# A change to a kernel

A Trainium2 kernel in raw Bass. Each change is traced through the code before it is run; then its result is given, and at the end why.

## The inputs

From the reference program:

~~~python
D_MODEL = 1024
BATCH = 1
SEQ = 512
DEPTH = 2
HEAD_DIM = 64
FOX_HEADS = 8
NSA_HEADS = 8
NSA_KV_HEADS = 2
NSA_GROUP = NSA_HEADS // NSA_KV_HEADS
CMP_BLOCK = 32
CMP_STRIDE = 16
CMP_HIDDEN = 4 * HEAD_DIM
SEL_BLOCK = 64
SEL_TOPK = 16
WINDOW = 512
Q_BLOCK = 128
ROPE_THETA = 500000.0
ROPE_DIM = HEAD_DIM // 4
D_FF = 4 * D_MODEL
RMS_EPS = 1e-6
FORGET_BIAS_INIT = 3.0
FORCE_SCORE = 1e6
NEG_BIG = -1e30
FOX_W = FOX_HEADS * HEAD_DIM
NSA_W = NSA_HEADS * HEAD_DIM
KV_W = NSA_KV_HEADS * HEAD_DIM
SPLITS = (FOX_W, FOX_W, FOX_W, FOX_HEADS, NSA_W, 6 * KV_W, 3 * NSA_HEADS, D_MODEL, D_MODEL)
D_IN = sum(SPLITS)
GRID_W = 64
ROPE_THETA_2 = 10000.0
EPS = 1e-6
PLE_DIM = 256
MLA_HEADS = 8
MLA_Q_LORA = 256
MLA_KV_LORA = 128
MLA_NOPE = 64
MLA_ROPE = 32
MLA_V = 64
GLA_HEADS = 4
GLA_DK = 64
GLA_DV = 128
GLA_GATE_RANK = 16
GLA_GATE_NORM = 16.0
GLA_CHUNK = 64
GQA_HEADS = 16
GQA_KV_HEADS = 4
GQA_HEAD_DIM = 64
N_EXPERTS = 16
EC_CAPACITY_FACTOR = 2
EXPERT_FF = 1024
def setup_inputs(seed=0):
    out = dict(first_inputs(seed))
    for name, value in second_inputs(seed + 1).items():
        if name != "x":
            out[name + "_2"] = value
    return out
def setup_inputs(seed=0):
    import zlib
    import numpy as np
    out = dict(_drawn_inputs(seed))
    spreads = {}
    factors = {'norm_mix': 5.205,
     'b_forget': 3.276,
     'cmp_pos': 8.0,
     'cmp_b1': 8.0,
     'cmp_b2': 6.051,
     'norm_mlp': 3.282,
     'mla_q_norm_2': 8.0,
     'mla_kv_norm_2': 8.0,
     'gla_gate_b_fwd_2': 8.0,
     'gla_gate_w_bwd_2': 3.178,
     'gla_gate_b_bwd_2': 8.0,
     'gla_norm_2': 8.0,
     'gqa_q_norm_2': 8.0,
     'gqa_k_norm_2': 8.0,
     'ple_gate_b_2': 8.0}
    for name, (base, spread) in spreads.items():
        noise = np.random.default_rng([zlib.crc32(name.encode()), seed]).standard_normal(out[name].shape)
        drawn = base * np.exp(spread * noise) if base else spread * noise
        out[name] = __import__('jax').numpy.asarray(drawn.astype(out[name].dtype))
    for name, factor in factors.items():
        out[name] = (out[name] * factor).astype(out[name].dtype)
    return out
~~~

## The kernel

This version passes the check below. Parts that the changes do not touch are left out, as marked.

~~~python
from contextlib import ExitStack, contextmanager
import numpy as np
import concourse.bass as bass
from concourse import mybir
F32 = mybir.dt.float32
F32R = mybir.dt.float32r
U32 = mybir.dt.uint32
ALU = mybir.AluOpType
ACT = mybir.ActivationFunctionType
AX = mybir.AxisListType
P = 128
T = 512
TT = T // P
D = 1024
DC = D // P
BANK = 512
NB = 8
RING = 4
SLOT = 2048
SPLITS = 2
EPS = 1e-6
NEG = -1e30
HD = 64
# ... lines 24 to 34 left out
NE = 16
CAP = 2 * T // NE
# ... lines 37 to 43 left out
    def __init__(self, eng, sem, base=0):
        self.eng, self.sem, self.n = eng, sem, base
# ... lines 46 to 65 left out
        self.hi, self.lo = hi, lo
    def __getitem__(self, key):
        return Pair(self.hi[key], self.lo[key])
def pair(nc, ctx, name, shape):
    return Pair(*(ctx.enter_context(nc.sbuf_tensor(f"{name}_{part}", shape, F32R)) for part in ("hi", "lo")))
def products(stationary, moving):
    return [(stationary.hi, moving.hi), (stationary.hi, moving.lo), (stationary.lo, moving.hi)]
class Ring:
    def __init__(self, nc, ctx):
        self.slots = ctx.enter_context(nc.sbuf_tensor("w_ring", [P, RING, SLOT], F32))
        self.sets = [[ctx.enter_context(nc.semaphore(f"w_ready{a}{s}")) for s in range(RING)] for a in range(2)]
        self.now = 0
    def slot(self, t, kc, n=None):
        return self.slots[:, t % RING, 0:kc * n if n else SLOT].rearrange("p (k n) -> p k n", k=kc)
    def prefetch(self, eng, tiles, n=RING):
# ... lines 81 to 83 left out
def W(dram, kc, c0, n, row0=0):
    return dram[row0:row0 + kc * P, c0:c0 + n].rearrange("(k p) n -> p k n", p=P)
def out(rows, cols, mm, a=None, v=None, behind=0):
    return Names(rows=rows, cols=cols, mm=mm, a=a, v=v, behind=behind)
def tile(kc, n, load, outs, fence=False, raw=False):
    return Names(kc=kc, n=n, load=load, outs=outs, fence=fence, raw=raw)
def flips(C, src, dst, n=DC, loads=()):
    return Names(C=C, src=src, dst=dst, n=n, loads=list(loads), rms=None)
def rms_flips(C, x, gain_dram, h, ring, tables):
    gain, st = tables[:, 0:DC], tables[:, DC:DC + 3 * TT].rearrange("p (a t) -> p a t", a=3)
    tm_rows = ring.slots[:, 2:4, :].rearrange("p a (b n) -> p (a b) n", n=D)
    return Names(C=C, src=lambda i, j: tm_rows[:, i, j * P:(j + 1) * P], dst=h, n=DC,
                 loads=[(gain, gain_dram.rearrange("(j p) -> p j", p=P))], rms=Names(x=x, gain=gain, st=st, rows=tm_rows))
def beside(names, sp, pe, act, dve, pool, sp_after=()):
    return Names(names=names, sp=sp, pe=pe, act=act, dve=dve, pool=pool, sp_after=dict(sp_after))
def gemm(nc, label, ps, ring, tiles, pre=0, nxt=(), lead=None, also=(), side=None, banks=NB):
# ... lines 100 to 116 left out
        done_a = [sum(o.a is not None for o in outs[:k + 1]) for k in range(len(outs))]
        done_v = [sum(o.v is not None for o in outs[:k + 1]) for k in range(len(outs))]
# ... lines 119 to 268 left out
def fm(w, acts, c0, rows, ks, **evac):
    return out(rows, T, [m for j, k in enumerate(ks) for m in products(w[:, j, c0:c0 + rows], acts[:, k, :])], **evac)
def tm(w, acts, i, c0, cols, ks, **evac):
    return out(P, cols, [m for j, k in enumerate(ks) for m in products(acts[:, k, i * P:(i + 1) * P], w[:, j, c0:c0 + cols])], **evac)
def to(dst, eng, scale=1.0, func=ACT.Copy):
    if eng == "A":
        return dict(a=lambda e, p, st: e.activation(dst, p, func, scale=scale))
    return dict(v=lambda e, p, st: e.tensor_scalar(dst, p, scale, None, ALU.mult))
# ... lines 277 to 313 left out
def norm_rows(nc, label, C, x, gain_dram, bias_dram, store=None):
    with ExitStack() as ctx:
        rows = ctx.enter_context(nc.sbuf_tensor(f"{label}_rows", [P, 2, D], F32))
        y = ctx.enter_context(nc.sbuf_tensor(f"{label}_y", [P, TT, D], F32))
        st = ctx.enter_context(nc.sbuf_tensor(f"{label}_st", [P, 5, TT], F32))
# ... lines 319 to 321 left out
        with stage(nc, label, "rows_in summed mean squares std rstd centred done stored") as (block, s):
# ... lines 323 to 335 left out
            def _(act):
                def total(i):
# ... lines 338 to 351 left out
            def _(dve):
# ... lines 353 to 357 left out
                for i in range(TT):
# ... lines 359 to 367 left out
                    else:
                        dve.scalar_tensor_tensor(y[:, i, :], x[:, i, :], col(LESS_MEAN, i), rows[:, 0, :], ALU.add, ALU.mult).then_inc(s.centred, 1)
                        dve.wait_ge(s.centred, i + 1)
                        dve.scalar_tensor_tensor(x[:, i, :], y[:, i, :], col(RSTD, i), rows[:, 1, :], ALU.mult, ALU.add).then_inc(s.done, 1)
S_BANK, T_BANK, O_BANK = 0, 4, 6
LAG = 3
def attention(nc, label, ps, C, groups, kind, oT, ring, nxt, cmp=None, scratch=None):
    units = [(g, i) for g in range(len(groups)) for i in range(TT)]
    nu = len(units)
    def keys(i):
        return {"causal": (i + 1) * P, "full": T}[kind]
# ... lines 379 to 388 left out
    pieces = [1 if c and (g == 0 or closes(g - 1)) else 0 for g, c in enumerate(gr.cmp for gr in groups)]
    mixed_by = [sum(TT + p for p in pieces[:g + 1]) for g in range(len(groups))]
    with ExitStack() as ctx:
        def sb(name, shape):
            return ctx.enter_context(nc.sbuf_tensor(f"{label}_{name}", shape, F32))
        sets = 1 if kind == "causal" else 2
        if cmp:
            probs = ring.slots[:, 2:4, :].rearrange("p a (b c n) -> p (a b) c n", b=2, c=2)
        else:
            probs = sb("probs", [P, LAG + 1, 2, T])
        probsT = sb("probsT", [P, sets, 2, TT, T])
# ... lines 400 to 406 stand in the diff
            def landing(g, i):
                n = keys(i)
                src = ps[:, T_BANK:T_BANK + 2, :].rearrange("p b n -> p (b n)")[:, 0:2 * n]
                return probsT[:, g % sets, :, 0:n // P, i * P:(i + 1) * P], src.rearrange("p (a k q) -> p a k q", a=2, q=P)
            def landed(eng, u):
                if on_act(u):
                    eng.wait_ge(s.copied_a, on_act(u))
                if on_dve(u):
                    eng.wait_ge(s.copied_v, on_dve(u))
# ... lines 416 to 419 left out
            def _(pe):
                def scores(u):
                    g, i = units[u]
                    n = keys(i)
                    if u >= 2:
                        pe.wait_ge(s.exped, 2 * (u - 1))
                    banks = [ps[:, S_BANK + 2 * (u % 2) + a, :] for a in range(2)]
# ... lines 427 to 498 left out
            @block.scalar
            def _(act):
                def exponentials(u):
                    g, i = units[u]
                    n = keys(i)
                    act.wait_ge(s.maxed, u + 1)
                    if u > LAG:
                        act.wait_ge(s.flipped, u - LAG)
                    if u >= 8:
# ... lines 508 to 514 stand in the diff
                        return
                    act.wait_ge(s.flipped, u + 1)
                    if g >= sets:
                        act.wait_ge(s.mixed, mixed_by[g - 1] - (TT - 1 - i) if kind == "causal" else mixed_by[g - 2])
                    act.activation(*landing(g, i), ACT.Copy).then_inc(s.copied_a, 1)
                def keep(g):
                    if closes(g):
                        act.wait_ge(s.mixed, mixed_by[g])
                        act.activation(oT.hi[:, groups[g].chunk, :], ps[:, O_BANK, :], ACT.Copy).then_inc(s.o_hi, 1)
                for step in range(nu + LAG + 2 + TT):
                    if cmp and step == 0:
# ... lines 526 to 532 left out
                    if cmp and step == LAG - 1:
                        act.wait_ge(s.c_flipped, 1)
                        act.activation(pcT[:, 0, :], ps[:, T_BANK, :], ACT.Copy).then_inc(s.c_copied, 1)
# ... lines 536 to 538 left out
            def _(pool):
                if cmp:
                    pool.wait_ge(s.c_inverse, 1)
                    shape = [P, 32, 32]
                    v = pc[:, :, :, :, :].rearrange("p a i r n -> p (a i r) n")
                    pool.tensor_tensor(v, v, c_small[:, 1, :].unsqueeze(2).broadcast_to(shape), ALU.mult).then_inc(s.c_normed, 1)
                for u in range(nu):
                    g, i = units[u]
                    n = keys(i)
                    pool.wait_ge(s.inverse, u + 1)
                    for a in range(2):
                        p = probs[:, u % (LAG + 1), a, 0:n]
                        if groups[g].gate:
                            ins = pool.tensor_scalar(p, p, inv[:, u % 8, a:a + 1], groups[g].gate(a, i), ALU.mult, ALU.mult)
                        else:
                            ins = pool.tensor_scalar(p, p, inv[:, u % 8, a:a + 1], None, ALU.mult)
                    ins.then_inc(s.normed, 1)
            @block.vector
            def _(dve):
                def peaks(u):
# ... lines 559 to 565 stand in the diff
                    if u >= 8:
                        dve.wait_ge(s.normed, u - 7)
                    dve.reciprocal(inv[:, u % 8, :], total[:, u % 8, :]).then_inc(s.inverse, 1)
                def take(u):
                    g, i = units[u]
                    if by_act[u]:
                        return
                    dve.wait_ge(s.flipped, u + 1)
                    if g >= sets:
                        dve.wait_ge(s.mixed, mixed_by[g - 1] - (TT - 1 - i) if kind == "causal" else mixed_by[g - 2])
                    dve.tensor_copy(*landing(g, i)).then_inc(s.copied_v, 1)
                def keep(g):
                    if closes(g):
                        c = groups[g].chunk
                        dve.wait_ge(s.o_hi, chunks_done[g])
                        dve.tensor_tensor(oT.lo[:, c, :], ps[:, O_BANK, :], oT.hi[:, c, :].bitcast(F32), ALU.subtract).then_inc(s.o_done, 1)
                v = pc[:, :, :, :, :].rearrange("p a i r n -> p (a i r) n") if cmp else None
                for step in range(nu + LAG + 2 + TT):
                    if cmp and step == 0:
                        dve.tensor_tensor(cmp.sel[:, :, :], C.ident[:, 0:H1].unsqueeze(2).broadcast_to([P, H1, P]),
                                          C.ident[:, LO:LO + H1].unsqueeze(2).broadcast_to([P, H1, P]), ALU.add).then_inc(s.sel_made, 1)
                        dve.wait_ge(s.c_scored, 1)
                        c_ps = ps[:, 6:8, :].rearrange("p a (j n) -> p (a j) n", n=32)
                        dve.tensor_reduce(c_small[:, 0, :], c_ps, AX.X, ALU.max).then_inc(s.c_max, 1)
                        dve.wait_ge(s.c_max, 1)
                        dve.tensor_tensor(v, c_ps, c_small[:, 0, :].unsqueeze(2).broadcast_to([P, 32, 32]), ALU.subtract).then_inc(s.c_less, 1)
# ... lines 592 to 613 left out
def rope(nc, label, ps, chunks, perm):
    with ExitStack() as ctx:
        tmp = ctx.enter_context(nc.sbuf_tensor(f"{label}_tmp", [P, 4, T], F32))
        with stage(nc, label, "swapped sined cosined added") as (block, s):
# ... lines 618 to 631 left out
            def _(dve):
                for n in range(len(chunks) + 1):
                    if n < len(chunks):
                        x, _, sin = chunks[n]
# ... lines 636 to 648 left out
    act_chain.link(act.activation(t, t, ACT.Exp, scale=-1.0))
    act.activation(t, t, ACT.Ln, bias=1.0).then_inc(dve_ready, 1)
# ... lines 651 to 658 left out
def block1_layer(nc, ps, ring, C, x, I, l):
    with ExitStack() as ctx:
        def sb(name, shape, c=ctx):
            return c.enter_context(nc.sbuf_tensor(name, shape, F32))
        w_in = I["w_in"][l]
# ... lines 664 to 666 left out
        with ExitStack() as c2:
            kvc, qa = sb("kvc", [P, 4, T], c2), sb("qa", [P, 4, T], c2)
            kc2, vc2 = kvc[:, 0:2, :], kvc[:, 2:4, :]
            negc = c2.enter_context(nc.sbuf_tensor("negc", [P, T], F32R))
# ... lines 671 to 684 left out
            def both(dst, ahead):
                def part(e, copy, p):
                    n = 0 if e == "A" else 1
                    copy(dst[0:64, n, :], p[64 * n:64 * n + 64])
                    return copy(dst[64:128, n, 0:T - ahead], p[64 * n:64 * n + 64, ahead:T])
                return dict(a=lambda e, p, st: part("A", lambda o, i: e.activation(o, i, ACT.Copy), p),
                            v=lambda e, p, st: part("V", lambda o, i: e.tensor_copy(o, i), p))
# ... lines 692 to 698 left out
            side = prepare_beside(ps, C, I, fg, g, kvc, negc, (qb, ksd, kwd), sga, sgb, tail, small, small_loads)
# ... lines 700 to 707 left out
            tiles += [gates(dst, COL_GA + 1024 * m + 256 * n, 2 * n) for m, dst in enumerate((sga, sgb)) for n in range(4)]
            kcmp, vcmp = side.kcmp, side.vcmp
            with ExitStack() as c3:
                lead = rms_flips(C, x, I["norm_mix"][l], h, ring, tail)
                with nc.allow_non_contiguous_dma("narrow columns"):
                    gemm(nc, "in", ps, ring, tiles, lead=lead, side=side, banks=PREP_BANKS)
            with ExitStack() as c3:
                sel = c3.enter_context(nc.sbuf_tensor("sel", [P, H1, P], F32R))
                def rows(a):
                    return slice(64 * a, 64 * a + 64)
                groups = []
# ... lines 719 to 731 stand in the diff
        with ExitStack() as c2:
            mixed = pair(nc, c2, "mixed", [P, DC, T])
            mixed_of.append(mixed)
            oT_of.append(h)
            w_out = residual_tiles(I["w_out"][l], mixed, x, 1.0)
            w_out[0].fence = True
            gemm(nc, "wy", ps, ring, y_tiles + w_out, 2)
    with ExitStack() as ctx:
        half = D_FF // 2
        yT = ctx.enter_context(nc.sbuf_tensor("yT", [P, DC, T], F32))
        h, u = pair(nc, ctx, "h2", [P, DC, T]), pair(nc, ctx, "u", [P, half // P, T])
        tmp = ctx.enter_context(nc.sbuf_tensor("relu", [P, 4, T], F32))
        def relu2(j):
            def a(e, p, st):
                if st.k >= 4:
                    e.wait_ge(st.s.evac_v, st.done_v[st.k - 4])
                st.chain.link(e.activation(tmp[:, st.k % 4, :], p, ACT.Relu))
                return e.activation(u.hi[:, j, :], tmp[:, st.k % 4, :], ACT.Square)
            def v(e, p, st):
                t = tmp[:, st.k % 4, :]
                st.chain.link(e.tensor_tensor(t, t, t, ALU.mult))
                return e.tensor_tensor(u.lo[:, j, :], t, u.hi[:, j, :].bitcast(F32), ALU.subtract)
# ... lines 754 to 764 left out
        tiles = up_tiles[0] + down_tiles[0] + up_tiles[1] + down_tiles[1]
        gemm(nc, "mlp", ps, ring, tiles, lead=rms_flips(C, x, I["norm_mlp"][l], h, ring, ctx.enter_context(nc.sbuf_tensor("n2_tables", [P, BANK], F32))))
        unflip_add(nc, "da", ps, C, yT, x)
def mix_tiles(I, l, sga, sgb):
    mixed_of, oT_of = [], []
    def first(j):
        return dict(v=lambda e, p, st: e.tensor_tensor(sga[:, j, :], p, sga[:, j, :], ALU.mult))
    def second(j):
        def v(e, p, st):
            mixed = mixed_of[0]
            st.chain.link(e.tensor_tensor(sgb[:, j, :], p, sgb[:, j, :], ALU.mult))
            e.wait_ge(st.s.evac_v, st.done_v[st.k - 4])
            st.chain.link(e.tensor_tensor(sga[:, j, :], sga[:, j, :], sgb[:, j, :], ALU.add))
            st.chain.link(e.tensor_copy(mixed.hi[:, j, :], sga[:, j, :]))
            return e.tensor_tensor(mixed.lo[:, j, :], sga[:, j, :], mixed.hi[:, j, :].bitcast(F32), ALU.subtract)
        return dict(v=v)
    tiles = [tile(4, 512, lambda slot, name=name, c=c: [(slot, W(I[name][l], 4, 512 * c, 512))],
                  lambda w, m=m, c=c, evac=evac: [out(P, T, [q for k in range(4) for q in products(w[:, k, j * P:(j + 1) * P], oT_of[0][:, 4 * m + k, :])],
                                                      **evac(4 * c + j)) for j in range(4)])
             for c in range(2) for m, (name, evac) in enumerate((("w_o_fox", first), ("w_o_nsa", second)))]
# ... lines 785 to 799 left out
def residual_tiles(w, actT, x, alpha):
    def add(i, n):
        d = x[:, i, 256 * n:256 * n + 256]
        return dict(v=lambda e, p, st: e.scalar_tensor_tensor(d, d, alpha, p, ALU.mult, ALU.add))
    return [tile(DC, 256, lambda slot, n=n: [(slot, W(w, DC, 256 * n, 256))],
                 lambda w, n=n: [tm(w, actT, i, 0, 256, range(DC), **add(i, n)) for i in range(TT)]) for n in range(4)]
def compress_tables(nc, ctx, I, l):
    def sb(name, shape):
        return ctx.enter_context(nc.sbuf_tensor(name, shape, F32))
# ... lines 809 to 821 left out
OUT_NARROW, OUT_BLOCKS, OUT_CMP, OUT_GA, OUT_GB = 6, 8, 29, 33, 41
# ... lines 823 to 827 left out
def prepare_beside(ps, C, I, fg, g, kvc, negc, rotated, sga, sgb, tail, small, small_loads):
    qb, ksd, kwd = rotated
    chunks = [(qb[:, j, :], j) for j in range(4)] + [(d[:, n, :], 4 + m) for m, d in enumerate((ksd, kwd)) for n in range(2)]
    pairs = len(chunks) // 2
    tmp, cos, sin, perm = sga[:, 0:4, :], sga[:, 4, :], sga[:, 5, :], sga[:, 7, 0:P]
    blk = sgb[:, 0:4, :].rearrange("p a n -> p (a n)")[:, 0:64 * N_CMP].rearrange("p (a j n) -> p a j n", a=2, j=16)
    fz, ft, ones = sgb[0:H1, 4, :], sgb[0:H1, 5:7, :], sgb[0:H1, 7, :]
# ... lines 835 to 839 left out
    FLIP_BANK, V_BANK, K_BANK, SWAP_BANK = 7, 7, 6, 6
    shape = [P, 2, 32]
    def sp(sp, s):
        for dst, src in ((cos, I["c_cos1"]), (sin, I["c_sin1"])):
            sp.dma_start(dst, src).then_inc(s.r_tables, 16)
    def load_small(sp, s):
        for dst, src in loads:
            sp.dma_start(dst, src).then_inc(s.small_in, 16)
    def swap_pair(p):
        def go(sp, s):
            for c in (2 * p, 2 * p + 1):
                k = chunks[c][1]
                sp.wait_ge(s.evac_a, s.done_a[k])
                if s.done_v[k]:
                    sp.wait_ge(s.evac_v, s.done_v[k])
            sp.wait_ge(s.r_zeroed, 1)
            if p >= 2:
                sp.wait_ge(s.r_added, 2 * (p - 1))
            for c in (2 * p, 2 * p + 1):
                x = chunks[c][0]
                for r in (0, 64):
                    sp.dma_start(tmp[r:r + 8, c % 4, :], x[r + 8:r + 16]).then_inc(s[f"r_swap{p}"], 16)
                    sp.dma_start(tmp[r + 8:r + 16, c % 4, :], x[r:r + 8]).then_inc(s[f"r_swap{p}"], 16)
        return go
    def rotate(p):
        def go(dve, s):
            dve.wait_ge(s[f"r_swap{p}"], 16 * 8)
            dve.wait_ge(s.r_tables, 32)
            for c in (2 * p, 2 * p + 1):
                dve.tensor_tensor(tmp[:, c % 4, :], tmp[:, c % 4, :], sin, ALU.mult).then_inc(s.r_sined, 1)
            for c in (2 * p, 2 * p + 1):
                x = chunks[c][0]
                dve.wait_ge(s.r_cosined, c + 1)
                dve.wait_ge(s.r_sined, c + 1)
                dve.tensor_tensor(x, x, tmp[:, c % 4, :], ALU.add).then_inc(s.r_added, 1)
        return go
    def pool(pool, s):
        pool.memset(tmp, 0.0).then_inc(s.r_zeroed, 1)
        pool.memset(ones, 1.0).then_inc(s.zeroed, 1)
        pool.memset(negc[:, :].bitcast(F32), 0.0).then_inc(s.zeroed, 1)
        pool.memset(kcmp, 0.0).then_inc(s.zeroed, 1)
        pool.memset(vcmp, 0.0).then_inc(s.zeroed, 1)
        pool.wait_ge(s.r_tables, 32)
        for p in range(pairs):
            pool.wait_ge(s[f"r_swap{p}"], 16 * 8)
            for c in (2 * p, 2 * p + 1):
                x = chunks[c][0]
                pool.tensor_tensor(x, x, cos, ALU.mult).then_inc(s.r_cosined, 1)
# ... lines 888 to 940 left out
        first = g[:, 0, 0:24].rearrange("p (h b) -> p h b", b=3)[:, :, 0]
# ... lines 942 to 962 left out
    side = beside(names, sp, {8: flip_gates, OUT_CMP: blocks_ready, OUT_GA + 1: second_layer, OUT_GA + 4: swap_compressed},
                  {11: forget, 13: open_gates, OUT_GA: rotations_done, OUT_GA + 2: keep_keys, OUT_GB + 4: forget_done},
                  {6: rotate(0), 7: rotate(1), 9: make_blocks, 11: rotate(2), 13: rotate(3), 15: sum_logs, OUT_GA + 3: keep_values, OUT_GA + 7: rotate_keys},
                  pool, {3: load_small, 6: swap_pair(0), 7: swap_pair(1), 8: swap_pair(2), 9: swap_pair(3)})
    side.update(kcmp=kcmp, vcmp=vcmp, h1=h1, blk=blk, b1=b1)
    return side
def sums_norm(nc, label, ps, C, jobs, add, back, ring=None, nxt=()):
    n_jobs, m = len(jobs), back.shape[0]
    with ExitStack() as ctx:
        sq = ctx.enter_context(nc.sbuf_tensor(f"{label}_sq", [P, 4, T], F32))
        r = ctx.enter_context(nc.sbuf_tensor(f"{label}_r", [m, 2, T], F32))
        rs, back_r = pair(nc, ctx, f"{label}_rs", [m, T]), ctx.enter_context(nc.sbuf_tensor(f"{label}_back", [m, n_jobs, P], F32R))
# ... lines 975 to 1011 left out
def gates_and_sums(nc, ps, tables, lr, cum):
    (cum, tot) = cum
    with ExitStack() as ctx:
        def sb(name, shape):
            return ctx.enter_context(nc.sbuf_tensor(name, shape, F32))
# ... lines 1017 to 1050 left out
def gla(nc, ps, ring, C, I, q, k, v, lr, r, og, tables):
    nch = T // GC
    with ExitStack() as ctx:
        def sb(name, shape, dt=F32):
            return ctx.enter_context(nc.sbuf_tensor(name, shape, dt))
# ... lines 1056 to 1085 left out
        st = ring.slots[:, :, :].rearrange("p (a b) (n e) -> p a b n e", a=2, n=nch)
        att = sb("att", [P, 2, 2, 2 * P])
        mask = sb("gmask", [P, 2, 2, 2 * P])
        gn, sg, sm = sb("gnorm", [P, P]), sb("gsq", [P, TT, 512]), sb("gsm", [P, 3, TT, 4])
# ... lines 1090 to 1185 left out
def even_mixer(nc, ps, ring, C, I, x, mixT, og, nxt):
    w_in, w_uq, w_ukv = I["w_in_even_2"][0], I["w_uq_2"][0], I["w_ukv_2"][0]
    E = EVEN
    with ExitStack() as ctx:
        def sb(name, shape, c=ctx):
            return c.enter_context(nc.sbuf_tensor(name, shape, F32))
        gains, add, back = sb("mla_g", [P, 3]), sb("add2", [P, 3, 2]), sb("back2", [2, 3, P])
        perm, cos, sin = sb("perm2", [96, 96]), sb("cos2", [96, T]), sb("sin2", [96, T])
        tables = [(gains[:, 0:2], I["mla_q_norm_2"][0].rearrange("(j p) -> p j", p=P)),
# ... lines 1195 to 1224 left out
        qh, kh, vm = sb("qh", [96, 8, T]), sb("kh", [96, 8, T]), sb("vm", [P, TT, 512])
        with ExitStack() as c2:
# ... lines 1227 to 1235 left out
            sums_norm(nc, "mn", ps, C, [(cq[:, 0, :], gains[:, 0:1]), (cq[:, 1, :], gains[:, 1:2]), (ckv[:, 0, :], gains[:, 2:3])],
                      add, back[:, :, :], ring, tiles)
            split_into(nc, "cs", [(cq[:, j, :] if j < 2 else ckv[:, 0, :], cs[:, j, :], None) for j in range(3)])
            gemm(nc, "uq", ps, ring, tiles, RING)
            rope(nc, "re", ps, [(c, cos, sin) for c in [qh[:, j, :] for j in range(8)] + [kx[:, :]]], perm)
            with stage(nc, "kp", "copied") as (block, s):
                @block.vector
                def _(dve):
                    for j in range(0, 8, 2):
                        dve.tensor_copy(kh[64:96, j, :], kx[64:96, :])
                @block.scalar
                def _(act):
# ... lines 1248 to 1272 stand in the diff
                    return e.activation(dst[64:128, 0, :], p[0:64], ACT.Copy)
                def v(e, p, st):
# ... lines 1275 to 1295 stand in the diff
        return ctx.enter_context(nc.sbuf_tensor(f"{name}{i}", shape, F32))
    rw, lg, aff = sb("rw", [P, DC, NE]), sb("lg", [P, TT, NE]), sb("aff", [P, TT, NE])
    mx, work, top = sb("mx", [P, 3, TT]), sb("work", [NE, 2, T]), sb("top", [NE, 8, 8])
    affT, ones = (pt[0:NE, 2 * m:2 * m + 2, :].rearrange("p t n -> p (t n)") for m in range(2))
    rws = pair(nc, ctx, f"rws{i}", [P, DC, NE])
    tri = [P, TT, NE]
    def sp(sp, s):
        with nc.allow_non_contiguous_dma("16 columns"):
            sp.dma_start(rw[:, :, :], I["router_w_2"][i].rearrange("(k p) n -> p k n", p=P)).then_inc(s.rw_in, 16)
        sp.dma_start(iota[:, :], I["c_iota"]).then_inc(s.iota_in, 16)
        sp.dma_start(pb[:, :], I["ple_gate_b_2"][i].rearrange("(a n) -> a n", a=4)).then_inc(s.pb_in, 16)
        for m in range(AHEAD):
            dst = E.front[:, m, :].rearrange("p (k n) -> p k n", k=2)
            sp.dma_start(dst, expert_rows(E.w1, RING + m)).then_inc(E.ready[m], 16)
        sp.wait_ge(s.placed, 1)
        sp.dma_start(pt[:, :, :], I["p_2"][i, 0].rearrange("(t p) n -> p t n", p=P)).then_inc(s.pt_in, 16)
    def pool(pool, s):
        pool.memset(ones[:, :], 1.0).then_inc(s.ones, 1)
        for t in range(TT):
            pool.wait_ge(s.x_hi, t + 1)
            pool.tensor_tensor(xs.lo[:, t, :], x[:, t, :], xs.hi[:, t, :].bitcast(F32), ALU.subtract).then_inc(s.x_lo, 1)
        pool.wait_ge(s.pos_done, 1)
        pool.tensor_copy(E.pos_now[:, :, :], pos[:, :, 0:2]).then_inc(s.staged, 1)
        pool.tensor_copy(E.aff_now.hi[:, :, :], aff_s.hi[:, :, 0:2]).then_inc(s.staged, 1)
        pool.tensor_copy(E.aff_now.lo[:, :, :], aff_s.lo[:, :, 0:2]).then_inc(s.staged, 1)
# ... lines 1321 to 1353 left out
    def gather_half(b):
        def go(pe, s):
            if b == 0:
                pe.wait_ge(s.selected, 1)
                pe.wait_ge(s.x_lo, TT)
            for j in range(4 * b, 4 * b + 4):
                mm = gather(pe, ps, ROUTE_A, xs, E, j)
            mm.then_inc(s.gathered, 1)
        return go
    def take_half(b):
        def go(act, s):
            act.wait_ge(s.gathered, b + 1)
            take_rows(act, ps, ROUTE_A, E, b).then_inc(s.xe_done, 1)
# ... lines 1367 to 1402 left out
        def go(dve, s):
            c = Chain(dve, s.top, 0 if lo == 0 else 1 + 2 * lo)
            if lo == 0:
                dve.wait_ge(s.aff_flipped, 1)
                c.link(dve.tensor_copy(affT[:, :], ps[0:NE, ROUTE_A, :]))
            for n in range(lo, hi):
                src = work[:, (n - 1) % 2, :] if n else affT[:, :]
                c.link(dve.max(top[:, n, :], src))
                c.link(dve.match_replace(work[:, n % 2, :], top[:, n, :], src, -1.0))
# ... lines 1412 to 1433 left out
AHEAD = 2
# ... lines 1435 to 1439 left out
    shape = [P, TT, 2, CAP]
# ... lines 1441 to 1451 left out
def experts(nc, ps, ring, C, w1, w3, w2, x, xs, iota, pos, aff_s, E, i):
# ... lines 1453 to 1458 left out
    with ExitStack() as ctx:
        def sb(name, shape, dt=F32):
            return ctx.enter_context(nc.sbuf_tensor(f"{name}{i}", shape, dt))
        back = sb("ex_back", [P, RING - AHEAD, SLOT])
        gate, hid, hidT = sb("gate", [P, 2, 512]), sb("hid", [P, 2, 512]), sb("hidT", [P, DC, P])
# ... lines 1464 to 1478 left out
        def first(it):
            return isinstance(it, int) and it == 0
# ... lines 1481 to 1654 left out
        def v(e, p, st):
            g = pg[0][:, t, cols]
            e.wait_ge(st.s.evac_a, st.done_a[4 * TT - 1])
            st.chain.link(e.tensor_tensor(g, p, g, ALU.mult))
            return e.scalar_tensor_tensor(x[:, t, cols], x[:, t, cols], ALPHA, g, ALU.mult, ALU.add)
        return out(P, 512, [m for k in range(2) for m in products(pT[0][:, k, t * P:(t + 1) * P], w[:, k, cols])], v=v)
# ... lines 1661 to 1664 left out
def block2_layer(nc, ps, ring, C, x, I, i):
    late = {n: [] for n in ("xT", "pT", "pb", "pg")}
    ple = ple_tiles(I, i, late["xT"], late["pT"], late["pb"], C, x, late["pg"])
    with ExitStack() as ctx:
# ... lines 1669 to 1673 left out
        else:
            og = ctx.enter_context(nc.sbuf_tensor("og", [P, TT, 512], F32))
            even_mixer(nc, ps, ring, C, I, x, mixT, og, w_o)
            lead = flips(C, lambda i, j: og[:, i, j * P:(j + 1) * P], mixT[:, 4:8, :], 4)
        gemm(nc, f"w_o{i}", ps, ring, w_o, RING, ple, lead)
    norm_rows(nc, f"ln1{i}", C, x, I["ln1_g_2"][i], I["ln1_b_2"][i])
    with ExitStack() as ctx:
        def sb(name, shape, c=ctx):
            return c.enter_context(nc.sbuf_tensor(f"{name}{i}", shape, F32))
# ... lines 1683 to 1687 left out
        E = Names(front=front, xe=xe, sel_now=sel_now, pos_now=pos_now, aff_now=aff_now,
                  ready=[ctx.enter_context(nc.semaphore(f"ex{i}_ready{n}")) for n in range(RING)], w1=I["w1_2"][i])
        with ExitStack() as c2:
# ... lines 1691 to 1694 left out
            side = route_beside(nc, c2, ps, C, x, xT, pt, pT, pb, I, iota, pos, aff_s, xs, E, i)
# ... lines 1696 to 1698 left out
def build(nc, I, result, sizes=None):
    with ExitStack() as ctx:
        def sb(name, shape):
            return ctx.enter_context(nc.sbuf_tensor(name, shape, F32))
        ps = ctx.enter_context(nc.psum_tensor("ps", [P, NB, BANK], F32))
        ring = Ring(nc, ctx)
        x = sb("x", [P, TT, D])
        columns = sb("columns", [P, 32])
        C = Names(ident=sb("ident", [P, P]), ones=sb("ones", [P, P]), cmp_row=columns[:, 0:1], eps=columns[:, 1:2],
                  **{n: ctx.enter_context(nc.sbuf_tensor(n, shape, F32R)) for n, shape in
                     (("ident_r", [P, P]), ("tri_neg", [P, P]), ("cmp_neg", [P, TT, 32]))})
        tri, cmp = ring.slots[:, 0, 0:P], ring.slots[:, 1, 0:P].rearrange("p (t n) -> p t n", t=TT)
# ... lines 1711 to 1736 left out
def constants():
# ... lines 1738 to 1746 left out
    c["c_cos1"], c["c_sin1"] = rope_tables(np.arange(T), inv, head * 2)
    c["c_cosc"], c["c_sinc"] = rope_tables(end, inv, head * 2)
    c["c_perm1"] = swap(P, (0, 64), 8)
    c["c_sin1"] = np.where((q % 64 < 8)[:, None], -c["c_sin1"], c["c_sin1"])
    for n, rot, rows, starts, size in ((2, 32, [16] * 64 + list(range(16)) * 2, (64,), 96), (3, 64, list(range(32)) * 4, (0, 64), P)):
        ax = rot // 2
        base = np.float32(10000.0) ** (-np.arange(0, ax, 2, dtype=np.float32) / np.float32(ax))
        row, col = np.arange(T) // 64, np.arange(T) % 64
        cr, sr = rope_tables(row, base, list(range(len(base))) + [len(base)])
# ... lines 1756 to 1769 stand in the diff
    c["c_gmask"] = np.stack([low.T, low])
    c["c_iota"] = np.tile(np.arange(CAP, dtype=np.float32), (P, 1))
    return {n: np.ascontiguousarray(a, dtype=np.float32) for n, a in c.items()}
def kernel(**inputs):
    import concourse.bacc as bacc
    from concourse.bass_utils import run_bass_kernel_spmd
    nc = bacc.Bacc("TRN2", target_bir_lowering=False, num_devices=1)
    arrays = {n: np.ascontiguousarray(a) for n, a in inputs.items()}
    arrays.update(constants())
    aps = {n: nc.dram_tensor(f"in_{n}", a.shape, mybir.dt.from_np(a.dtype), kind="ExternalInput").ap() for n, a in arrays.items()}
# ... lines 1780 to 1783 left out
~~~

## The check

Each version is built for the chip and then run in the instruction-level simulator with its race detector on. The run must end, and the outputs must be finite and agree with the reference within bounds. A version can fail by a data race, a semaphore race, a deadlock, NaN or inf, wrong values, a read of memory that it has not written, or a refusal by the build. The simulator fills memory that was never written with NaN and refuses most reads of bytes that still belong to an earlier tile.

## Change 1, to the kernel above

~~~diff
--- before.py
+++ after.py
@@ -400,7 +400,7 @@
         top, total, inv = (sb(n, [P, 8, 2]) for n in ("top", "total", "inv"))
         if cmp:
             pc, pcT, c_small = scratch[:, 0:2, :].rearrange("p a (i r n) -> p a i r n", i=TT, r=4), scratch[:, 2:4, :], sb("csmall", [P, 2, 32])
-        names = "scored maxed exped inverse normed flipped copied_a copied_v mixed o_hi o_done"
+        names = "scored peaked maxed exped inverse normed flipped copied_a copied_v mixed o_hi o_done"
         if cmp:
             names += " sel_made c_scored c_max c_less c_exped c_sum c_inverse c_normed c_flipped c_copied"
         with stage(nc, label, names) as (block, s):
@@ -508,7 +508,8 @@
                         act.wait_ge(s.inverse, u - 7)
                     for a in range(2):
                         act.activation(probs[:, u % (LAG + 1), a, 0:n], ps[:, S_BANK + 2 * (u % 2) + a, 0:n], ACT.Exp,
-                                       bias=top[:, u % 8, a:a + 1], accum_out=total[:, u % 8, a:a + 1]).then_inc(s.exped, 1)
+                                       bias=top[:, u % 8, a:a + 1], accum_out=total[:, u % 8, a:a + 1],
+                                       scale=groups[g].sharp(i)[:, a:a + 1] if groups[g].sharp else 1.0).then_inc(s.exped, 1)
                 def take(u):
                     g, i = units[u]
                     if not by_act[u]:
@@ -559,7 +560,12 @@
                     g, i = units[u]
                     dve.wait_ge(s.scored, u + 1)
                     b = S_BANK + 2 * (u % 2)
-                    dve.tensor_reduce(top[:, u % 8, :], ps[:, b:b + 2, 0:keys(i)], AX.X, ALU.max, negate=True).then_inc(s.maxed, 1)
+                    peak = dve.tensor_reduce(top[:, u % 8, :], ps[:, b:b + 2, 0:keys(i)], AX.X, ALU.max, negate=True)
+                    if groups[g].sharp:
+                        peak.then_inc(s.peaked, 1)
+                        dve.wait_ge(s.peaked, u + 1)
+                        peak = dve.tensor_tensor(top[:, u % 8, :], top[:, u % 8, :], groups[g].sharp(i), ALU.mult)
+                    peak.then_inc(s.maxed, 1)
                 def inverses(u):
                     g, i = units[u]
                     dve.wait_ge(s.exped, 2 * (u + 1))
@@ -719,13 +725,13 @@
                 for c in range(4):
                     groups.append(Names(chunk=c, qk=lambda a, c=c: (qa[rows(a), c, :], ka[rows(a), c, :]),
                                         v=lambda a, kb, c=c: va[:, kb, 128 * c + 64 * a:128 * c + 64 * a + 64],
-                                        bias=lambda a, n, c=c: (sel[:, 2 * c + a, :], negc[:, 0:n]), gate=None, cmp=None))
+                                        bias=lambda a, n, c=c: (sel[:, 2 * c + a, :], negc[:, 0:n]), gate=None, cmp=None, sharp=None))
                 for c in range(4):
                     for b, kk in ((1, ksd), (2, kwd)):
                         groups.append(Names(chunk=4 + c, qk=lambda a, c=c, kk=kk: (qb[rows(a), c, :], kk[rows(a), c // 2, :]),
                                             v=lambda a, kb, c=c, b=b: vsw[:, kb, (b - 1) * 128 + c // 2 * 64:(b - 1) * 128 + c // 2 * 64 + 64],
                                             bias=None, gate=lambda a, i, c=c, b=b: g[:, i, 6 * c + 3 * a + b:6 * c + 3 * a + b + 1],
-                                            cmp=slice(32 * c, 32 * c + 32) if b == 1 else None))
+                                            cmp=slice(32 * c, 32 * c + 32) if b == 1 else None, sharp=None))
                 cmp = Names(sel=sel, qk=lambda c, a: (qb[rows(a), c, :], kcmp[rows(a), c // 2, :]), v=vcmp,
                             gate=g[:, :, 0:24:3].rearrange("q i (r a) -> q a i r", a=2))
                 attention(nc, "at", ps, C, groups, "causal", h, ring, y_tiles, cmp, kvc)
@@ -1248,25 +1254,17 @@
                     for j in range(1, 8, 2):
                         act.activation(kh[64:96, j, :], kx[64:96, :], ACT.Copy)
         groups = [Names(chunk=c, qk=lambda a, c=c: (qh[:, 2 * c + a, :], kh[:, 2 * c + a, :]),
-                        v=lambda a, kb, c=c: vm[:, kb, HD * (2 * c + a):HD * (2 * c + a) + HD], bias=None, gate=None, cmp=None) for c in range(4)]
+                        v=lambda a, kb, c=c: vm[:, kb, HD * (2 * c + a):HD * (2 * c + a) + HD], bias=None, gate=None, cmp=None, sharp=None) for c in range(4)]
         attention(nc, "mla", ps, C, groups, "full", mixT, ring, nxt)
 def odd_mixer(nc, ps, ring, C, I, x, mixT, nxt):
     w_in = I["w_in_odd_2"][0]
     with ExitStack() as ctx:
         def sb(name, shape, c=ctx):
             return c.enter_context(nc.sbuf_tensor(name, shape, F32))
-        gains, add, back = sb("gqa_g", [P, 2]), sb("add3", [P, 12, 24]), sb("back3", [24, 12, P])
-        perm, cos, sin = sb("perm3", [P, P]), sb("cos3", [P, T]), sb("sin3", [P, T])
-        gn = [I[n][0].rearrange("(d a) -> d a", a=1) for n in ("gqa_q_norm_2", "gqa_k_norm_2")]
-        tables = ([(gains[64 * m:64 * m + 64, n:n + 1], gn[n]) for m in range(2) for n in range(2)]
-                  + [(add[:, :, :], I["c_add3"]), (back[:, :, :], I["c_back3"]), (perm[:, :], I["c_perm3"]), (cos[:, :], I["c_cos3"]),
-                     (sin[:, :], I["c_sin3"])])
-        q, k, v = sb("oq", [P, 8, T]), sb("ok", [P, 4, T]), sb("ov", [P, TT, 256])
+        q, k, v, rq = sb("oq", [P, 8, T]), sb("ok", [P, 4, T]), sb("ov", [P, TT, 256]), sb("orq", [P, TT, 16])
         with ExitStack() as c2:
             h = pair(nc, c2, "xT_o", [P, DC, T])
-            tiles = [tile(DC, 256, lambda slot, n=n: [(slot, W(w_in, DC, 256 * n, 256))],
-                          lambda w, n=n: [fm(w, h, 128 * j, P, range(DC), **to(q[:, 2 * n + j, :], "AV"[j])) for j in range(2)])
-                     for n in range(4)]
+            side = heads_beside(nc, c2, ps, C, I, q, k, rq)
             def both(dst):
                 def a(e, p, st):
                     e.activation(dst[0:64, 0, :], p[0:64], ACT.Copy)
@@ -1275,21 +1273,164 @@
                     e.tensor_copy(dst[0:64, 1, :], p[64:128])
                     return e.tensor_copy(dst[64:128, 1, :], p[64:128])
                 return dict(a=a, v=v)
-            tiles.append(tile(DC, 256, lambda slot: [(slot, W(w_in, DC, 1024, 256))],
-                              lambda w: [fm(w, h, 128 * j, P, range(DC), **both(k[:, 2 * j:2 * j + 2, :])) for j in range(2)]))
+            tiles = [tile(DC, 256, lambda slot: [(slot, W(w_in, DC, 1024, 256))],
+                          lambda w: [fm(w, h, 128 * j, P, range(DC), **both(k[:, 2 * j:2 * j + 2, :])) for j in range(2)])]
+            tiles += [tile(DC, 256, lambda slot, n=n: [(slot, W(w_in, DC, 256 * n, 256))],
+                           lambda w, n=n: [fm(w, h, 128 * j, P, range(DC), **side.query(2 * n + j)) for j in range(2)])
+                      for n in range(4)]
             tiles.append(tile(DC, 256, lambda slot: [(slot, W(w_in, DC, 1280, 256))],
                               lambda w: [tm(w, h, i, 0, 256, range(DC), **to(v[:, i, :], "AV"[i % 2])) for i in range(TT)]))
             with nc.allow_non_contiguous_dma("narrow columns"):
-                gemm(nc, "oi", ps, ring, tiles, lead=flips(C, lambda i, j: x[:, i, j * P:(j + 1) * P], h), also=tables)
-        with ExitStack() as c2:
-            chunks = [q[:, j, :] for j in range(8)] + [k[:, j, :] for j in range(4)]
-            sums_norm(nc, "on", ps, C, [(c, gains[:, (n >= 8):(n >= 8) + 1]) for n, c in enumerate(chunks)], add, back[:, :, :])
-            rope(nc, "ro", ps, [(c, cos, sin) for c in chunks], perm)
+                gemm(nc, "oi", ps, ring, tiles, lead=flips(C, lambda i, j: x[:, i, j * P:(j + 1) * P], h), side=side, banks=HEAD_BANKS)
         def rows(a):
             return slice(64 * a, 64 * a + 64)
         groups = [Names(chunk=c, qk=lambda a, c=c: (q[rows(a), c, :], k[rows(a), c // 2, :]),
-                        v=lambda a, kb, c=c: v[:, kb, HD * (c // 2):HD * (c // 2) + HD], bias=None, gate=None, cmp=None) for c in range(8)]
+                        v=lambda a, kb, c=c: v[:, kb, HD * (c // 2):HD * (c // 2) + HD], bias=None, gate=None, cmp=None,
+                        sharp=lambda i, c=c: rq[:, i, 2 * c:2 * c + 2]) for c in range(8)]
         attention(nc, "gqa", ps, C, groups, "full", mixT, ring, nxt)
+HEAD_BANKS = 4
+def heads_beside(nc, ctx, ps, C, I, q, k, rq):
+    def sb(name, shape, dt=F32):
+        return ctx.enter_context(nc.sbuf_tensor(name, shape, dt))
+    Q_OUT, V_OUT = 2, 10
+    turning = [(q[:, 0:2, :], 0), (q[:, 2:4, :], 1), (k[:, :, :], None), (q[:, 4:6, :], 2), (q[:, 6:8, :], 3)]
+    before = [sum(x.shape[1] for x, _ in turning[:n]) for n in range(len(turning) + 1)]
+    gains, ones, back = sb("gqa_g", [P, 2]), sb("add3", [P, 4]), sb("back3", [8, 4, P])
+    back_r = sb("back3_r", [8, 4, P], F32R)
+    cos, sin = sb("cos3", [P, T]), sb("sin3", [P, T])
+    sq, tmp = sb("on_sq", [P, 4, T]), sb("on_tmp", [P, 4, T])
+    rk, rs = sb("on_rk", [P, TT, 8]), pair(nc, ctx, "on_rs", [8, T])
+    gn = [I[n][0].rearrange("(d a) -> d a", a=1) for n in ("gqa_q_norm_2", "gqa_k_norm_2")]
+    tables = ([(gains[64 * m:64 * m + 64, n:n + 1], gn[n]) for m in range(2) for n in range(2)]
+              + [(ones[:, :], I["c_add3"]), (back[:, :, :], I["c_back3"]), (cos[:, :], I["c_cos3"]), (sin[:, :], I["c_sin3"])])
+    SUM_BANK, FLIP_BANK, SPREAD_BANK = 4, 5, 6
+    k_sums = ps[:, SUM_BANK, 0:32].rearrange("p (i h) -> p i h", i=TT)
+    q_sums = ps[:, SUM_BANK, 64:128].rearrange("p (i h) -> p i h", i=TT)
+    def query(c):
+        def a(e, p, st):
+            if c >= 4:
+                e.wait_ge(st.s.n_summed, 1 + (c - 4) // 2 + 1)
+            elif c == 0:
+                e.wait_ge(st.s.n_summed, 1)
+            return e.activation(sq[:, c % 4, :], p, ACT.Square)
+        def v(e, p, st):
+            return e.tensor_scalar(q[:, c, :], p, gains[:, 0:1], None, ALU.mult)
+        return dict(a=a, v=v)
+    def sp(sp, s):
+        pass
+    def load_tables(sp, s):
+        for dst, src in tables:
+            sp.dma_start(dst, src).then_inc(s.n_tables, 16)
+    def swaps(sp, s):
+        for n, (x, g) in enumerate(turning):
+            if g is not None:
+                sp.wait_ge(s.evac_v, s.done_v[Q_OUT + 2 * g + 1])
+            for m in range(x.shape[1]):
+                c = before[n] + m
+                if g is None:
+                    sp.wait_ge(s.n_scaled, m + 1)
+                if c >= 4:
+                    sp.wait_ge(s.n_added, c - 3)
+                for b in (0, 64):
+                    sp.dma_start(tmp[b:b + 32, c % 4, :], x[b + 32:b + 64, m, :]).then_inc(s[f"n_swap{n}"], 16)
+                    sp.dma_start(tmp[b + 32:b + 64, c % 4, :], x[b:b + 32, m, :]).then_inc(s[f"n_swap{n}"], 16)
+    def square_keys(act, s):
+        act.wait_ge(s.n_tables, 16 * len(tables))
+        act.activation(back_r[:, :, :], back[:, :, :], ACT.Copy).then_inc(s.n_ones, 1)
+        act.wait_ge(s.evac_a, s.done_a[1])
+        act.wait_ge(s.evac_v, s.done_v[1])
+        for m in range(4):
+            act.activation(sq[:, m, :], k[:, m, :], ACT.Square).then_inc(s.n_squared, 1)
+    def tables_in(dve, s):
+        dve.wait_ge(s.n_tables, 16 * len(tables))
+    def sum_keys(pe, s):
+        pe.wait_ge(s.n_tables, 16 * len(tables))
+        pe.wait_ge(s.n_squared, 4)
+        for m in range(4):
+            for i in range(TT):
+                mm = pe.matmul(k_sums[:, i, 2 * m:2 * m + 2], sq[:, m, i * P:(i + 1) * P], ones[:, 0:2], start=True, stop=True)
+        mm.then_inc(s.n_summed, 1)
+    def sum_queries(g):
+        def go(pe, s):
+            pe.wait_ge(s.evac_a, s.done_a[Q_OUT + 2 * g + 1])
+            pe.wait_ge(s.n_std, g + 1)
+            for m in (2 * g, 2 * g + 1):
+                for i in range(TT):
+                    mm = pe.matmul(q_sums[:, i, 2 * m:2 * m + 2], sq[:, m % 4, i * P:(i + 1) * P], ones[:, 0:2], start=True, stop=True)
+            mm.then_inc(s.n_summed, 1)
+        return go
+    def root_keys(act, s):
+        act.wait_ge(s.n_summed, 1)
+        act.activation(rk[:, :, :], k_sums, ACT.Sqrt, scale=1.0 / HD, bias=C.eps[:, :]).then_inc(s.n_std, 1)
+    def root_queries(g):
+        def go(act, s):
+            act.wait_ge(s.n_summed, g + 2)
+            act.activation(rq[:, :, 4 * g:4 * g + 4], q_sums[:, :, 4 * g:4 * g + 4], ACT.Sqrt, bias=ones[:, 2:3]).then_inc(s.n_std, 1)
+        return go
+    def invert_keys(dve, s):
+        dve.wait_ge(s.n_std, 1)
+        dve.reciprocal(rk[:, :, :], rk[:, :, :]).then_inc(s.n_inverse, 1)
+    def invert_queries(g):
+        def go(dve, s):
+            dve.wait_ge(s.n_std, g + 2)
+            dve.reciprocal(rq[:, :, 4 * g:4 * g + 4], rq[:, :, 4 * g:4 * g + 4]).then_inc(s.n_inverse, 1)
+        return go
+    def flip_keys(pe, s):
+        pe.wait_ge(s.n_inverse, 1)
+        for i in range(TT):
+            mm = pe.transpose(ps[0:8, FLIP_BANK, i * P:(i + 1) * P], rk[:, i, :], C.ident[:, :])
+        mm.then_inc(s.n_flipped, 1)
+    def split_hi(act, s):
+        act.wait_ge(s.n_flipped, 1)
+        act.activation(rs.hi[:, :], ps[0:8, FLIP_BANK, :], ACT.Copy).then_inc(s.n_hi, 1)
+    def split_lo(dve, s):
+        dve.wait_ge(s.n_hi, 1)
+        dve.tensor_tensor(rs.lo[:, :], ps[0:8, FLIP_BANK, :], rs.hi[:, :].bitcast(F32), ALU.subtract).then_inc(s.n_lo, 1)
+    def spread_keys(pe, s):
+        pe.wait_ge(s.n_lo, 1)
+        pe.wait_ge(s.n_ones, 1)
+        for m in range(4):
+            if m >= 2:
+                pe.wait_ge(s.n_scaled, m - 1)
+            pe.matmul(ps[:, SPREAD_BANK + m % 2, :], back_r[:, m, :], rs.hi[:, :], start=True, stop=False)
+            pe.matmul(ps[:, SPREAD_BANK + m % 2, :], back_r[:, m, :], rs.lo[:, :], start=False, stop=True).then_inc(s.n_spread, 1)
+    def scale_keys(dve, s):
+        for m in range(4):
+            dve.wait_ge(s.n_spread, m + 1)
+            dve.scalar_tensor_tensor(k[:, m, :], k[:, m, :], gains[:, 1:2], ps[:, SPREAD_BANK + m % 2, :], ALU.mult, ALU.mult).then_inc(s.n_scaled, 1)
+    def rotate(n):
+        x = turning[n][0]
+        chunks = range(before[n], before[n + 1])
+        def go(dve, s):
+            dve.wait_ge(s[f"n_swap{n}"], 64 * len(chunks))
+            for c in chunks:
+                dve.tensor_tensor(tmp[:, c % 4, :], tmp[:, c % 4, :], sin[:, :], ALU.mult).then_inc(s.n_sined, 1)
+            for m, c in enumerate(chunks):
+                dve.wait_ge(s.n_cosined, c + 1)
+                dve.wait_ge(s.n_sined, c + 1)
+                dve.tensor_tensor(x[:, m, :], x[:, m, :], tmp[:, c % 4, :], ALU.add).then_inc(s.n_added, 1)
+        return go
+    def then(first, second):
+        def go(eng, s):
+            first(eng, s)
+            second(eng, s)
+        return go
+    def pool(pool, s):
+        pool.wait_ge(s.n_tables, 16 * len(tables))
+        for n, (x, _) in enumerate(turning):
+            pool.wait_ge(s[f"n_swap{n}"], 64 * x.shape[1])
+            for m in range(x.shape[1]):
+                pool.tensor_tensor(x[:, m, :], x[:, m, :], cos[:, :], ALU.mult).then_inc(s.n_cosined, 1)
+    names = ("n_tables n_ones n_squared n_summed n_std n_inverse n_flipped n_hi n_lo n_spread n_scaled n_swap0 n_swap1 n_swap2 n_swap3 n_swap4 "
+             "n_cosined n_sined n_added")
+    side = beside(names, sp,
+                  {3: sum_keys, 5: then(flip_keys, sum_queries(0)), 6: spread_keys, 7: sum_queries(1), 9: sum_queries(2), V_OUT + 1: sum_queries(3)},
+                  {2: square_keys, 4: root_keys, 5: split_hi, 6: root_queries(0), 8: root_queries(1), V_OUT: root_queries(2), V_OUT + 2: root_queries(3)},
+                  {2: tables_in, 4: invert_keys, 5: then(split_lo, rotate(0)), 6: scale_keys, 7: then(invert_queries(0), rotate(1)), 8: rotate(2),
+                   9: then(invert_queries(1), rotate(3)), V_OUT: invert_queries(2), V_OUT + 2: rotate(4), V_OUT + 3: invert_queries(3)},
+                  pool, {1: load_tables, 5: swaps})
+    side.update(query=query)
+    return side
 ROUTE_A, ROUTE_B = 6, 7
 def route_beside(nc, ctx, ps, C, x, xT, pt, pT, pb, I, iota, pos, aff_s, xs, E, i):
     def sb(name, shape):
@@ -1756,14 +1897,16 @@
         cc, sc = rope_tables(col, base, list(range(len(base))))
         cos, sin = (np.concatenate([a[:-1], b, a[-1:]]) for a, b in ((cr, cc), (sr, sc)))
         c[f"c_cos{n}"], c[f"c_sin{n}"], c[f"c_perm{n}"] = cos[rows], sin[rows], swap(size, starts, rot // 2)
-    for n, row_of in ((2, [(0, 0, 256), (0, 0, 256), (1, 1, 128)]), (3, [(2 * j, 2 * j + 1, HD) for j in range(12)])):
+    c["c_sin3"] = np.where((q % 64 < 32)[:, None], -c["c_sin3"], c["c_sin3"])
+    c["c_add3"] = np.stack([q < HD, q >= HD, np.full(P, HD * EPS), 0 * q], 1)
+    c["c_back3"] = np.stack([np.stack([(q // HD == r % 2) & (m == r // 2) for m in range(4)]) for r in range(8)])
+    for n, row_of in ((2, [(0, 0, 256), (0, 0, 256), (1, 1, 128)]),):
         m = max(b for _, b, _ in row_of) + 1
         add = np.zeros((P, len(row_of), m), np.float32)
         for j, (a, b, width) in enumerate(row_of):
             add[0:HD, j, a] = 1.0 / width
             add[HD:P, j, b] = 1.0 / width
-        scale = np.array([HD ** -0.5 if n == 3 and j < 8 else 1.0 for j in range(len(row_of))])
-        c[f"c_add{n}"], c[f"c_back{n}"] = add, (add > 0).transpose(2, 1, 0) * scale[None, :, None]
+        c[f"c_add{n}"], c[f"c_back{n}"] = add, (add > 0).transpose(2, 1, 0)
     c["c_zero"] = np.zeros((GRANK, 256))
     c["c_reset"] = np.tile((np.arange(T) % GC != 0).astype(np.float32), (P, 1))
     low = np.kron(np.eye(2), np.tril(np.ones((GC, GC))))
~~~

### Trace

1. Hunks in order.
- Names: semaphore `peaked` joins the attention stage.
- `exponentials`: `scale` becomes a [P,1] slice of `sharp(i)`, or 1.0.
- `peaks`: optional multiply of `top[:, u % 8, :]` by `sharp(i)`, then `maxed`.
- Block 1 and MLA groups: `sharp=None`.
- Odd mixer: `rq` [128,4,16] added, old tables removed, key tile moved first, `sums_norm` and `rope` removed, gemm limited to banks 0-3 with a side.
- `heads_beside`: buffers `sq`, `tmp`, `rk`, `rs`, `back_r`, banks 4-7, 19 semaphores.
- Constants: signed `c_sin3`, `c_add3` [128,4], `c_back3` [8,4,128].

2. Attention order. Could PE overwrite a score bank still being reduced? At u=0 the reduce raises `peaked` to 1, DVE waits for it, multiplies, and raises `maxed` to 1; ACT waits for `maxed` 1. At u=2 PE waits `exped` 2, which follows that whole chain. At the last unit, u=31, `peaked` reaches 32, and every GQA group increments it. The in-place multiply has its same-engine wait, which the Trainium skill's VectorE page requires because DRAIN does not make read-after-write safe. With `sharp=None` the only increment is `maxed`, as before.

3. Attention values. `top` is -max(raw), times a positive rq. ACT computes exp(rq*raw - rq*max), so the exponent peaks at about 0. `accum_out` still sums it. A scale operand per partition is legal by the ScalarE page. The partition is the query token, as in `rq[:, i, 2 * c:2 * c + 2]`.

4. Query norm. `ones[:, 0:2]` sums squares over each 64-row half. The bias HD*EPS gives sqrt(sum+64*eps) = 8*sqrt(mean+eps), and its reciprocal includes the removed HD**-0.5. The square is taken from the raw PSUM value, before the gain; q carries the gain. Rotation commutes with a scalar per token. Group g=3 fills columns 12:16, the last of 16.

5. Key norm. `k_sums[:, i, 2m:2m+2]` gives [128,4,8]; four transposes give rows 0:8. Row r=2m+half meets `back_r[r, m, q]`, nonzero where q//64 equals r%2 and m equals r//2. Shapes are [8,128] by [8,512], both F32R. `k * gain * spread` is the normalised key. The `c_sin3` sign follows the `c_sin1` form: negative in the first half of each swapped pair, here 32 wide. `tmp` swaps 0:32 with 32:64 and 64:96 with 96:128, so every row is written before it is read and no memset is needed.

6. Outputs: keys 0-1, queries 2-9, values 10-13. `Q_OUT, V_OUT = 2, 10` agrees. Where a side entry runs relative to its output's evacuation lies in left-out lines. Table use before out 2 and `square_keys` before query(0) fit the entry running first.

7. `sq` reuse. `square_keys` fills slots 0-3 after `done_a[1]` and `done_v[1]`. PE waits `n_squared` 4 and raises `n_summed` to 1. Query c=0 waits 1. c=4,5 wait 2, after `sum_queries(0)` read slots 0,1. c=6,7 wait 3, after slots 2,3 were read. Is there a cycle at c=4 (out 6)? PE's entry 5 needs outs 2,3 evacuated and `n_std` 1, both available before ACT reaches out 6. c=6 needs PE entry 7, which needs `done_a[5]` and `n_std` 2 from ACT entry 6. No cycle appears.

8. Bank 4. `sum_queries(g)` waits `n_std` g+1, so the ACT reader before it has completed: keys for g=0, `root_queries(2)` for g=3. `root_queries(3)` waits `n_summed` 5 and `invert_queries(3)` waits `n_std` 5. PE and ACT never meet in the bank. All sums are single start/stop groups, so the cleared written-bits lose nothing.

9. Banks 5-7. ACT reads bank 5 under `n_hi`, and DVE waits `n_hi` before reading it. The spread alternates 6,7,6,7; m=2 waits `n_scaled` 1 and m=3 waits 2. DVE's `scale_keys` waits `n_spread` m+1. DVE entry 5 holds `rotate(0)` ahead of it: that needs swap0, hence `done_v[3]` and the Pool multiply, none of which needs PE entry 6.

10. SP. Six tiles exist, so `5: swaps` follows the last weight load if the key is the load number; no later load can be blocked behind it. Turning sizes 2,2,4,2,2 give `before` 0,2,4,8,10,12. Chunk 4 waits `n_added` 1 and chunk 7 waits 4, which `rotate(1)` at DVE entry 7 supplies before `rotate(2)` at 8. Chunk 8 waits 5, chunk 11 waits 8. Set 2 counts 4*64=256, matching `64 * len(chunks)`. Set 4 waits `done_v[9]`, and `rotate(4)` is at 12. Each slot's earlier reader has finished when it is refilled. Waits are for full totals, as the DMA page demands.

11. Pool and DVE on x. Pool multiplies in place only after all the set's swap DMAs landed. DVE adds after `n_cosined` c+1 and `n_sined` c+1. For keys the swap waits `n_scaled` m+1. All operands are in SBUF, so Pool is legal.

12. Two readers of one gemm bank: `query` gives `a` and `v` together. `relu2` has the same form, and its `v` reads `tmp` and `u.hi` written by its `a` with no wait of its own, so the gemm must order v behind a. The removed `both` query-free paths had no other waits to lose: `sums_norm` and `rope` ordered themselves.

13. Space. The odd stage: mixT pair 32768, q 16384, k 8192, v 4096, rq 256, h 32768, gains and ones 24, both backs 4096, cos/sin 4096, sq/tmp 16384, rk 128, rs 4096: 123288. The passing MLP stage: yT 16384, h2 32768, u 65536, relu 8192, tables 2048: 124928, with the same ring, x and gemm beneath. The new stage is 1640 bytes smaller, if mixT is the only outer buffer, whose declaration is left out.

14. First reads. `gains`, `ones`, `back`, `cos`, `sin` come from eight DMAs, count 128, waited for by ACT, DVE, PE and Pool. `rq` is fully inverted before the stage ends. `back_r` is guarded by `n_ones`.

15. Weighing: no race, cycle or wrong factor was found. The riskiest new access is the reuse of `sq` slots 0-3 by queries, closed by `e.wait_ge(st.s.n_summed, 1 + (c - 4) // 2 + 1)`. Remaining risk is the unseen side placement and space. The forecast is that the version passes.

Verdict before the run: it passes the check (chance of passing: 82 in 100).

### Result

The version passed the check. It also gave the right result on a Trainium2 chip.

## Why change 1 passed

A near version failed with a data race:

~~~text
PsumBankConflict: PSUM bank conflict (core 0): Activation READ(ps) and the earlier PE WRITE(ps) both use PSUM bank 4, partitions 0-31, and nothing orders them: the earlier instruction is PE instruction #11728 and engine Activation is only synchronized with PE instructions through #11720.
Prior Instruction I-12976 :  PE Matmult out=[dt.float32@ps_set+2166:[[4096, 128], [1, 2]]] in=[dt.float32@add3_set:[[4, 128], [1, 2]], dt.float32@on_sq_set+1920:[[2048, 128], [1, 128]]] start_tensor_calc=True stop_tensor_calc=True tile_size=(128, 128) tile_position=(0, 0)  update:S[oi_n_summed]++1
[cut]
~~~

From that version to this one:

~~~diff
--- before.py
+++ after.py
@@ -1354,4 +1354,5 @@
         def go(pe, s):
             pe.wait_ge(s.evac_a, s.done_a[Q_OUT + 2 * g + 1])
+            pe.wait_ge(s.n_std, g + 1)
             for m in (2 * g, 2 * g + 1):
                 for i in range(TT):
@@ -1425,5 +1426,5 @@
     side = beside(names, sp,
                   {3: sum_keys, 5: then(flip_keys, sum_queries(0)), 6: spread_keys, 7: sum_queries(1), 9: sum_queries(2), V_OUT + 1: sum_queries(3)},
-                  {2: square_keys, 4: root_keys, 5: split_hi, 7: root_queries(0), 9: root_queries(1), V_OUT: root_queries(2), V_OUT + 2: root_queries(3)},
+                  {2: square_keys, 4: root_keys, 5: split_hi, 6: root_queries(0), 8: root_queries(1), V_OUT: root_queries(2), V_OUT + 2: root_queries(3)},
                   {2: tables_in, 4: invert_keys, 5: then(split_lo, rotate(0)), 6: scale_keys, 7: then(invert_queries(0), rotate(1)), 8: rotate(2),
                    9: then(invert_queries(1), rotate(3)), V_OUT: invert_queries(2), V_OUT + 2: rotate(4), V_OUT + 3: invert_queries(3)},
~~~

The likeliest break was bank 4. `k_sums` and `q_sums` share it, PE writes it in five rounds, and ACT reads it between rounds.

The near version's message names a PE write at `ps_set+2166`: 2166 − 2048 − 64 = 54 = 3·16 + 6, so i=3, m=3. The source `on_sq_set+1920` (3·512 + 3·128) agrees. It is the last matmul of `sum_queries(1)`.

There PE waited only for `s.evac_a` at `s.done_a[Q_OUT + 2 * g + 1]`, the square of output 5, with `root_queries(0)` later on ACT, at entry 7. The message does not name the ACT read; likely it is that `Sqrt`. It waits for `n_summed` 2, which `sum_queries(0)` had already met, so nothing held PE back.

Here `pe.wait_ge(s.n_std, g + 1)` asks for 2, which only a completed `root_queries(0)` gives; g=2 and g=3 ask for 3 and 4, and g=0 asks for the keys' root. In the other direction ACT waits `n_summed` at g + 2. `root_queries(0)` and `root_queries(1)` also move one entry earlier; their effect apart from the wait was not run.

The deciding rule is the Trainium skill's PSUM page, and the message: engines are kept apart per bank and quadrant, not per column, so disjoint columns do not help.

The trace in hindsight. The forecast was right. Step 8 decided it: it pairs `n_std` g+1 with `n_summed` g+2 on bank 4, and its two counts of 5, for `n_summed` and `n_std` at g=3, recount correctly.

Step 9 is false in "ACT reads bank 5 under `n_hi`": `split_hi` waits `n_flipped` 1 and raises `n_hi`. Step 12 is false in "The removed `both`": `both` stays and serves the key tile, now first.

Steps 6, 7 and 10 rested on unseen side placement, step 12 on the unseen order of `a` and `v`, and step 13 on the unseen mixT. The pass settles that the build found space and that the simulator met no cycle or race there. The sum in step 13, 123288, recounts.

To carry over. When side work lets PE refill columns of a PSUM bank that ACT reads between rounds, check that each new round waits for the previous read's completion, not merely for the input buffer to be ready; disjoint columns of the same bank and quadrant still conflict.
